# A change to a kernel

A Trainium2 kernel in raw Bass. Each change is traced through the code before it is run; then its result is given, and at the end why.

## The inputs

From the reference program:

~~~python
D_MODEL = 2048
BATCH = 1
SEQ = 256
DEPTH = 1
POOL_WIDTH = D_MODEL // 2
POOL_WINDOWS = (2, 4, 8, 16)
N_POOL_GROUPS = len(POOL_WINDOWS)
POOL_GROUP = POOL_WIDTH // N_POOL_GROUPS
N_Q_HEADS = 16
N_KV_HEADS = 4
GROUP = N_Q_HEADS // N_KV_HEADS
HEAD_DIM = D_MODEL // N_Q_HEADS
NSA_WIDTH = N_Q_HEADS * HEAD_DIM
KV_WIDTH = N_KV_HEADS * HEAD_DIM
CMP_BLOCK = 32
CMP_STRIDE = 16
CMP_HIDDEN = 2 * HEAD_DIM
SEL_BLOCK = 64
N_SEL = 16
WINDOW = 512
Q_BLOCK = 128
ROPE_THETA = 10000.0
EPS = 1e-6
NEG = -1e30
FORCE = 1e6
N_BRANCHES = 2
IN_SPLITS = (POOL_WIDTH, POOL_WIDTH, NSA_WIDTH, KV_WIDTH, KV_WIDTH, KV_WIDTH, KV_WIDTH,
             KV_WIDTH, KV_WIDTH, NSA_WIDTH, 3 * N_Q_HEADS)
D_IN = sum(IN_SPLITS)
CHUNK = 64
N_MEM = 256
N_BRANCH = 3
D_CONV = D_MODEL // 2
CONV_WIDTH = 31
ATTN_HEAD_DIM = 64
D_ATTN = D_MODEL // 2
N_ATTN_HEADS = D_ATTN // ATTN_HEAD_DIM
LEFT_CHUNKS = 8
BAND = LEFT_CHUNKS + 1
MAX_REL = 256
N_MEM_HEADS = 4
D_MEM = D_MODEL // 2
def setup_inputs(seed=0):
    out = dict(first_inputs(seed))
    for name, value in second_inputs(seed + 1).items():
        if name != "x":
            out[name + "_2"] = value
    return out
def setup_inputs(seed=0):
    import zlib
    import numpy as np
    out = dict(_drawn_inputs(seed))
    spreads = {}
    factors = {'cmp_pe_k': 8.0,
     'cmp_w1_k': 2.922,
     'cmp_w2_k': 2.794,
     'cmp_pe_v': 6.514,
     'b_merge': 8.0,
     'mem_norm_g_2': 8.0,
     'gate_b_2': 4.125,
     'conv_b_2': 14.578,
     'conv_ln_b_2': 29.385,
     'rel_bias_2': 25.253,
     'ffn_conv_b_2': 11.954,
     'conv_ln_g_2': 8.0,
     'ffn_norm_g_2': 4.615}
    for name, (base, spread) in spreads.items():
        noise = np.random.default_rng([zlib.crc32(name.encode()), seed]).standard_normal(out[name].shape)
        drawn = base * np.exp(spread * noise) if base else spread * noise
        out[name] = __import__('jax').numpy.asarray(drawn.astype(out[name].dtype))
    for name, factor in factors.items():
        out[name] = (out[name] * factor).astype(out[name].dtype)
    return out
~~~

## The kernel

This version passes the check below. Parts that the changes do not touch are left out, as marked.

~~~python
from contextlib import ExitStack
import numpy as np
import concourse.bass as bass
from concourse import mybir
F32 = mybir.dt.float32
F32R = mybir.dt.float32r
ALU = mybir.AluOpType
ACT = mybir.ActivationFunctionType
AX = mybir.AxisListType
P = 128
T = 256
D = 2048
KD = D // P
POOL_WIDTH = 1024
HEADS, KV_HEADS, HEAD_DIM = 16, 4, 128
KV_WIDTH = KV_HEADS * HEAD_DIM
CMP_BLOCK, CMP_STRIDE = 32, 16
N_CMP = (T - CMP_BLOCK) // CMP_STRIDE + 1
N_BLOCKS = KV_HEADS * N_CMP
N_GATES = 3 * HEADS
EPS = 1e-6
NEG = -1e30
D_CONV, CONV_WIDTH = 1024, 31
D_ATTN, A_HEADS, A_DIM, CHUNK, MAX_REL = 1024, 16, 64, 64, 256
N_MEM, M_HEADS, M_DIM = 256, 4, 256
D_FF = 5632
FFN_TAPS = 3
UNIT = 256
TILE_K = 8
WIDE, WIDE_K = 512, 4
C_UPOOL = 0
C_GPOOL = C_UPOOL + POOL_WIDTH
C_Q = C_GPOOL + POOL_WIDTH
C_KC = C_Q + D
C_VC = C_KC + KV_WIDTH
C_KS = C_VC + KV_WIDTH
C_VS = C_KS + KV_WIDTH
C_KW = C_VS + KV_WIDTH
C_VW = C_KW + KV_WIDTH
C_GNSA = C_VW + KV_WIDTH
# ... lines 41 to 46 left out
C2_QM = C2_V + D_ATTN
# ... lines 48 to 68 left out
        at, n = CONST_AT[name]
# ... lines 70 to 101 left out
SIGNALS = """
    w_hi w_lo w_lo_first tile
    h_sq h_ms norm_col h_apply h_hi h_lo
# ... lines 105 to 117 stand in the diff
    d_const0 d_const d_vec d_xin0 d_xin1 d_xin2 d_xin3 d_raw0 d_raw1 d_raw2 d_w2k d_w2v
# ... lines 119 to 121 left out
SLOTS = 3
# ... lines 123 to 127 left out
def two_blocks(nc, A, out):
    with ExitStack() as ctx:
        S = {name: ctx.enter_context(nc.semaphore(name)) for name in SIGNALS.split()}
# ... lines 131 to 135 left out
        def at(name, kb, shape, dt=F32):
            names[0] += 1
            size = 4 * int(np.prod(shape[1:]))
# ... lines 139 to 146 stand in the diff
        stats = at("stats", 206.25, [P, 128])
# ... lines 148 to 157 left out
        def halves(bank):
            return bank[:, :].rearrange("p (c t) -> p c t", c=2)
# ... lines 160 to 179 stand in the diff
        x_rows, out_rows = by_rows(A["x_rows"]), by_rows(out)
        x2_dram = nc.dram_tensor("x2_scratch", (P, 2 * D), F32).ap().rearrange("p (o n) -> p o n", o=2)
        wide_cols = lambda c: slice(c * WIDE, (c + 1) * WIDE)
        x_sb = at("x", RC, [P, KD, T])
# ... lines 184 to 197 stand in the diff
        kc_t = at("kc", 182.25, [P, KV_HEADS, 16])
# ... lines 199 to 201 left out
        w2_sb = [at("w2k", 190, [P, 2, HEAD_DIM]), at("w2v", 191, [P, 2, HEAD_DIM])]
# ... lines 203 to 209 stand in the diff
        pooled = [Split("pooled", 191.375, 193.375, 2, lambda k: ("pooled_lo", 1))]
# ... lines 211 to 219 left out
        x2_scaled = [at("x2_scaled", (168, 180)[i], [P, 2, WIDE]) for i in range(2)]
# ... lines 221 to 229 stand in the diff
        yc = Split("yc", RX, RX + 8, 8, lambda k: ("yc_lo", k // 2 + 1))
# ... lines 231 to 241 left out
        qm = at("q_mem", RA + 8, [P, 8, T])
# ... lines 243 to 257 left out
        units, tiles, FIRST, LAST = [], [], {}, {}
        uses = []
        def unit(name, i, w, rows, col, moving, form="channel", n=UNIT):
            nk = (rows[1] - rows[0]) // P
            view = (w.rearrange("p (k n) -> p k n", n=n) if form == "narrow"
                    else w[rows[0]:rows[1], col:col + n].rearrange("(k p) n -> p k n", p=P))
            step = {UNIT: TILE_K, WIDE: WIDE_K}.get(n, nk)
            FIRST[name, i] = len(tiles)
            for a in range(0, nk, step):
                tiles.append((view[:, a:min(a + step, nk), :], len(units), a))
            LAST[name, i] = len(tiles) - 1
            units.append((name, i, moving, form, n, len(uses)))
            uses.extend((len(units) - 1, o) for o in range(2 if n == WIDE or form == "joint" else 1))
        w_in, w_in2, rows = A["w_in"], A["w_in_2"], (0, D)
        w1 = [A["cmp_w1_" + s].rearrange("l d f -> (l d) f") for s in "kv"]
        for s, col in enumerate((C_KC, C_VC)):
# ... lines 274 to 280 stand in the diff
        unit("gates", 0, A["w_gates"], rows, 0, h, "narrow", N_GATES)
# ... lines 282 to 293 stand in the diff
                unit("mix", 3, A["pool_mix"][3], (0, UNIT), 0, pooled[3])
            unit("ya", c, A["w_pool_out"], (0, POOL_WIDTH), c * WIDE, ypool, "token", WIDE)
# ... lines 296 to 308 stand in the diff
            unit("glu_a", j, w_in2, rows, C2_A + j * UNIT, xn)
# ... lines 310 to 314 left out
        for u in range(2):
            unit("v2", u, w_in2, rows, C2_V + u * WIDE, xn, "token", WIDE)
# ... lines 317 to 323 stand in the diff
        for c in range(4):
# ... lines 325 to 332 left out
        before = [("h_ms", 0), ("h_std", 0), ("split", 0), ("h_apply", 0), ("split", 1), ("h_apply", 1), ("split", 2),
                  ("h_apply", 2), ("h_apply", 3)]
        beside = [[] for _ in range(N_TILES)]
        def place(tile, name, i):
            beside[tile].append((name, i))
        for s, t in enumerate((LAST["raw", 1], LAST["cmp", 0])):
# ... lines 339 to 341 left out
            c = LAST["cmp", s]
# ... lines 343 to 348 stand in the diff
            t = LAST["rope", 11] + 4 * hd
# ... lines 350 to 391 left out
        steps = []
# ... lines 393 to 430 left out
        def lo_ready(t):
# ... lines 432 to 437 stand in the diff
            return 2 * n + o + 1 if n < 4 else 8 + 2 * (2 * (n - 4) + o + 1)
        def released(u, o):
            name, i = units[u][:2]
# ... lines 441 to 464 stand in the diff
        def turned(c, j):
# ... lines 466 to 469 left out
        def wide_bank(name, i, o):
            u = units[[u[:2] for u in units].index((name, i))]
            return main[(u[5] + o) % 3], ("tile", tile_done(name, i)) if o else ("half", wide.index((name, i)) + 1)
        block = ctx.enter_context(nc.Block())
# ... lines 474 to 479 stand in the diff
            for j in range(4):
                e.dma_start(x_sb[:, 4 * j:4 * j + 4, :], xT[:, 4 * j:4 * j + 4, :]).then_inc(S[f"d_xin{j}"], 16)
            e.dma_start(vecs, A["vecs"]).then_inc(S["d_vec"], 16)
# ... lines 483 to 495 left out
        def _(e):
            held = {}
            def chunk_there(moving, k):
                name, v = moving.made(k)
                if held.get(name, 0) < v:
                    e.wait_ge(S[name], v)
                    held[name] = v
            def three(dst, first, a, b, c, d):
                e.matmul(dst, a, b, start=first, stop=True, skip_group_check=True)
                e.matmul(dst, a, d, start=False, stop=True, skip_group_check=True)
                return e.matmul(dst, c, b, start=False, stop=True, skip_group_check=True)
            def work(t):
                _, u, a = tiles[t]
                name, i, mv, form, n, use = units[u]
                bank = main[use % 3]
                src, hi, lo = parts_of(t)
                nk = src.shape[1]
# ... lines 513 to 520 left out
                    return
# ... lines 522 to 544 stand in the diff
                    bank, tok = main[(use + o) % 3], slice(o * P, (o + 1) * P)
# ... lines 546 to 555 left out
            def joint_work(t, name, i, mv, use, hi, lo, nk, a):
                for o in range(2):
                    bank, cols = main[(use + o) % 3], slice(o * P, (o + 1) * P)
                    if o and a == 0:
                        for sig, v in released(*uses[use - 2]):
# ... lines 561 to 567 stand in the diff
                    elif t == LAST[name, i]:
                        m.then_inc(S["half"], 1)
            def h_ms(_):
# ... lines 571 to 719 left out
            def h2_val(hd):
# ... lines 721 to 726 left out
                else:
                    e.wait_ge(S["turned_lo"], 2 * KD)
# ... lines 729 to 739 stand in the diff
                        x = e.matmul(SA[:, qt * T:(qt + 1) * T], qm[:, 2 * m + i, qt * P:(qt + 1) * P], k_mem[:, 2 * m + i, :],
# ... lines 741 to 752 left out
            def hm_val(m):
                e.wait_ge(S["hm_pt"], m + 1)
# ... lines 755 to 761 stand in the diff
# ... lines 762 to 764 left out
            steps = {"h_ms": h_ms, "hid": hid_turn, "kc_mm": kc_mm, "vc_mm": vc_mm, "gate_turn": gate_turn, "h1_score": h1_score,
# ... lines 766 to 776 left out
            for o in range(2):
                for t in range(N_TILES - SLOTS, N_TILES):
                    _, u, a = tiles[t]
                    name, i, mv, form, n, use = units[u]
                    src, hi, lo = parts_of(t)
# ... lines 782 to 784 left out
        def _(e):
            def split(t):
                src, hi, _ = parts_of(t)
                e.wait_ge(S[f"d_raw{t % SLOTS}"], 16 * (t // SLOTS + 1))
                if t >= SLOTS:
                    e.wait_ge(S["tile"], t - SLOTS + 1)
                e.activation(hi, src, ACT.Copy).then_inc(S["w_hi"], 1)
            def preload_sqrt(_):
# ... lines 793 to 804 stand in the diff
                    e.wait_ge(S[full], count)
                    e.activation(dst[:, o, :], bank[:, :], ACT.Copy).then_inc(S[sig], 1)
            def v_out(i):
                wide_out("v_tok", i, (v_sel, v_win)[i], "v_tok")
# ... lines 809 to 827 stand in the diff
                e.activation(pooled[g].hi, pu, ACT.Copy).then_inc(S["pooled_hi"], 1)
            def mix_out(g, z):
                if g == 0:
                    e.wait_ge(S["tile"], tile_done("cmp", 1))
                e.wait_ge(S["mix_dve"], 2 * g + 2)
                e.activation(pair(ypool.hi, g), pp[0], ACT.Copy).then_inc(S["ypool_hi"], 1)
            def gate0_out(c):
                for o in range(2):
                    e.wait_ge(S["g0_add"], 2 * c + o + 1)
                    e.activation(th1[:, o, :], th1[:, o, :], ACT.Tanh, scale=0.5).then_inc(S["g0_tanh"], 1)
            def gate1_out(c):
                for o in range(2):
# ... lines 840 to 851 stand in the diff
                    e.activation(pair(of.hi, 2 * c + b), turned_bank(c, b), ACT.Copy).then_inc(S["turned_hi"], 2)
# ... lines 853 to 857 left out
            def m2_hi(c):
                if c == 0:
# ... lines 860 to 868 stand in the diff
                    e.wait_ge(S["glu_done"], j)
                e.activation(a_buf, z, ACT.Copy, scale=0.5).then_inc(S["a_copy"], 1)
            def g_out(j, z):
# ... lines 872 to 878 left out
            def k2_out(u, z):
                e.copy(pair(k2, u), z).then_inc(S["qkv2"], 1)
            def v2_out(u):
                wide_out("v2", u, v2[:, :, u * WIDE:(u + 1) * WIDE], "qkv2")
            def gt_out(n):
# ... lines 884 to 893 stand in the diff
                    e.wait_ge(S[full], count)
# ... lines 895 to 897 left out
            def ff_taps(n):
                j, which = n // 2, n % 2
                dst = (fv, fg)[which][j % 2]
# ... lines 901 to 904 left out
                for i in range(2):
                    m = e.activation(dst[:, i, :], fz[which][:, i, :], ACT.Identity, bias=vec("ffn_b", k0 + i),
                                     scale=vec("ffn_w", (k0 + i) * FFN_TAPS + 2))
# ... lines 908 to 1185 left out
            for t in range(N_TILES):
# ... lines 1187 to 1189 left out
                if t == LAST[name, i] and name in evac:
                    if (name, i) in wide:
                        evac[name](i)
                    else:
                        bank, full = bank_of(name, i)
# ... lines 1195 to 1200 left out
        def _(e):
            def split(t):
                src, hi, lo = parts_of(t)
                if t < SLOTS:
                    return
                e.wait_ge(S["w_hi"], t + 1)
                e.tensor_tensor(lo, src, hi.bitcast(F32), ALU.subtract).then_inc(S["w_lo"], 1)
# ... lines 1208 to 1214 stand in the diff
                sin = const("sin").unsqueeze(1).broadcast_to([P, 2, T])
# ... lines 1216 to 1242 stand in the diff
                        e.wait_ge(S["up_dve"], n)
                    e.tensor_tensor(dst[:, :, d:], src[:, :, d:], src[:, :, :T - d], ALU.add).then_inc(S["up_dve"], 1)
                    e.tensor_copy(dst[:, :, 0:d], src[:, :, 0:d]).then_inc(S["up_dve"], 1)
                    n += 2
                    src = dst
                rc = const("rcnt")[:, 16 * g:16 * g + 16].unsqueeze(1).broadcast_to([P, 2, 16])
                e.wait_ge(S["up_dve"], n)
                e.tensor_tensor(src[:, :, 0:16], src[:, :, 0:16], rc, ALU.mult).then_inc(S["up_dve"], 1)
                e.scalar_tensor_tensor(pu[:, :, 16:], src[:, :, 16:], 1.0 / w, pu[:, :, 16:], ALU.mult, ALU.subtract).then_inc(S["up_dve"], 1)
                e.wait_ge(S["up_dve"], n + 1)
                e.tensor_tensor(pu[:, :, 0:16], src[:, :, 0:16], pu[:, :, 0:16], ALU.subtract).then_inc(S["up_dve"], 1)
# ... lines 1254 to 1259 stand in the diff
                    k = 2 * g + c
                    e.scalar_tensor_tensor(pp[0][:, c, :], z[:, c, :], vec("pool_scale", k), pgate[:, k, :], ALU.mult,
                                           ALU.mult).then_inc(S["mix_dve"], 1)
# ... lines 1263 to 1272 left out
            def gate1_out(c):
                e.wait_ge(S["d_gate"], 32 * 5)
# ... lines 1275 to 1282 stand in the diff
                e.wait_ge(S["h1_out"], 2 * c + 2)
                e.tensor_tensor(o, o, th, ALU.mult).then_inc(S["gn_dve"], 1)
# ... lines 1285 to 1299 left out
                    e.tensor_tensor(pair(of.lo, 2 * c + b), turned_bank(c, b), v, ALU.subtract).then_inc(S["turned_lo"], 2)
# ... lines 1301 to 1322 left out
                    e.tensor_tensor(th2[:, o, :], wide_full("gt", n, o), th2[:, o, :], ALU.add).then_inc(S["gt_add"], 1)
# ... lines 1324 to 1330 left out
                        e.scalar_tensor_tensor(m, th, 1.0, z, ALU.add, ALU.mult).then_inc(S["y_dve"], 1)
                    else:
                        e.scalar_tensor_tensor(th, th, 1.0, z, ALU.add, ALU.mult).then_inc(S["y_dve"], 1)
                        e.wait_ge(S["y_dve"], y_count(n, o) - 1)
                        e.scalar_tensor_tensor(m, m, 0.5 if br == 1 else 1.0, th, ALU.mult, ALU.add).then_inc(S["y_dve"], 1)
# ... lines 1336 to 1338 left out
                    e.scalar_tensor_tensor(hres[:, o, wide_cols(c)], wide_full("wo", c, o), 0.5, x2r[c % 2][:, o, :], ALU.mult,
                                           ALU.add).then_inc(S["h_done"], 1)
# ... lines 1341 to 1347 left out
                    e.tensor_tensor(fz[n % 2][:, o, :], wide_bank("ff", n, o)[0][:, 0:T], fr[n % 2][:, o, :],
                                    ALU.add).then_inc(S["ff_add"], 1)
# ... lines 1350 to 1373 left out
            def row_rstd_of(n, rows_, squares, before_):
                e.wait_ge(S["row_sq"], squares)
                e.tensor_reduce(row_sum[n][:, rows_], row_sums[n][:, rows_, :], AX.X, ALU.add).then_inc(S["tn_sum"], 1)
                e.wait_ge(S["tn_std"], before_ + 1)
# ... lines 1378 to 1384 stand in the diff
                for j in range(8):
# ... lines 1386 to 1390 left out
                        e.tensor_tensor(pair(x_squares, j), pair(x_sb, j), pair(x_sb, j), ALU.mult).then_inc(S["h_ms"], 1)
                        n += 1
                        e.wait_ge(S["h_ms"], n)
                    e.tensor_tensor(a, a, b, ALU.add).then_inc(S["h_ms"], 1)
                    n += 1
            def h_std(_):
# ... lines 1397 to 1535 left out
                e.tensor_reduce(sumsq, cy.rearrange("p k t -> p t k"), AX.X, ALU.add).then_inc(S["cv_sum"], 1)
# ... lines 1537 to 1541 left out
                    e.scalar_tensor_tensor(v, mean, -1.0 / D_CONV, v, ALU.mult, ALU.add).then_inc(S["cv_center"], 1)
            def cv_sum2(_):
                e.wait_ge(S["cv_sq"], 1)
                e.tensor_reduce(sumsq, glu[:, :, 0:T].rearrange("p k t -> p t k"), AX.X, ALU.add).then_inc(S["cv_sum"], 1)
# ... lines 1546 to 1551 left out
                    e.tensor_tensor(v, v, rstd.unsqueeze(1).broadcast_to([P, 4, T]), ALU.mult).then_inc(S["cv_scale"], 1)
# ... lines 1553 to 1555 left out
                e.scalar_tensor_tensor(v, ln_tmp[j % 2], 1.0, v, ALU.add, ALU.mult).then_inc(S["cv_silu"], 1)
# ... lines 1557 to 1623 left out
            def fn_gain(c):
                if c == 0:
                    e.wait_ge(S["d_gain"], 16 * 5)
                for o in range(2):
# ... lines 1628 to 1634 stand in the diff
                     "h2_prob": h2_prob, "ao_split": ao_lo, "hm_score": hm_soft, "hm_val": mo_lo, "hn_split": hn_lo, "merged_split": merged_lo, "m2_split": m2_lo,
# ... lines 1636 to 1654 left out
        def _(e):
# ... lines 1656 to 1676 left out
                    e.tensor_tensor(pair(mn.lo, j), msq[j % 4], pair(mn.hi, j).bitcast(F32), ALU.subtract).then_inc(S["mn_lo"], 1)
# ... lines 1678 to 1688 left out
            def ff_out(n):
# ... lines 1690 to 1692 left out
                e.wait_ge(S["ff_add"], 2 * n + 2)
# ... lines 1694 to 1702 stand in the diff
            for t in range(N_TILES):
# ... lines 1704 to 1718 left out
    parts = {
        "norm_w": chunks(layer("norm_w")), "pool_scale": chunks(layer("pool_scale")),
        "pe_k": layer("cmp_pe_k").T, "pe_v": layer("cmp_pe_v").T,
        "mix_norm": chunks(layer("mix_norm_g_2")), "mem_norm": chunks(layer("mem_norm_g_2")),
        "conv_w": taps(layer("conv_w_2")), "conv_b": chunks(layer("conv_b_2")),
        "ln_g": chunks(layer("conv_ln_g_2")), "ln_b": chunks(layer("conv_ln_b_2")),
# ... lines 1725 to 1750 left out
~~~

## The check

Each version is built for the chip and then run in the instruction-level simulator with its race detector on. The run must end, and the outputs must be finite and agree with the reference within bounds. A version can fail by a data race, a semaphore race, a deadlock, NaN or inf, wrong values, a read of memory that it has not written, or a refusal by the build. The simulator fills memory that was never written with NaN and refuses most reads of bytes that still belong to an earlier tile.

## Change 1, to the kernel above

~~~diff
--- before.py
+++ after.py
@@ -105,13 +105,13 @@
     raw rope_swap rope_dve v_tok half kb_add kb_pad kb_hi kb_lo cmp_tanh cmp_rows cmp_turn hid w2_mm kc_sw kc_dve vc
     gate_tanh gate_rows gate_turn gate6
     h1_score h1_mask h1_exp h1_coef h1_p h1_flip h1_pt_act h1_pt_dve h1_val h1_out
-    gp_tanh gp_done up_copy up_dve pooled_hi pooled_lo mix_dve ypool_hi ypool_lo
+    gp_tanh gp_done up_dve pooled_hi pooled_lo mix_dve ypool_hi ypool_lo
     g0_add g0_tanh ya_done g1_add g1_tanh gn_tanh gn_dve o_hi o_lo yb_dve x1_done
     std rstd nm_sq nm_add nm_apply mn_hi mn_lo turn row_sq tn_sum tn_std tn_rstd x2_done x2_scaled turned_hi turned_lo
     mkv a_copy gl_tanh glu_done glu_pad qkv2
-    cv_first cv_tap cv_sum cv_center cv_sq cv_scale cv_gain cv_tanh cv_silu yc_hi yc_lo
+    right joined cv_first cv_tap cv_sum cv_center cv_sq cv_scale cv_gain cv_tanh cv_silu yc_hi yc_lo
     h2_bias h2_score h2_mask h2_exp h2_prob h2_flip h2_pt h2_val h2_out
-    gt_add gt_tanh y_dve qm ao_hi ao_lo
+    gt_add gt_tanh y_dve ao_hi ao_lo
     hm_score hm_max hm_exp hm_prob hm_flip hm_pt hm_val hm_out mo_hi mo_lo
     h_done ff_right ff_add ff_z ff_id ff_tap ff_tanh ff_gate gated_hi gated_lo down
     fn_gain fn_out_dve fn_out_act
@@ -139,8 +139,8 @@
             assert kb * KB + size <= ARENA, (name, kb, size)
             return nc.alloc_sbuf_tensor_at(f"{name}_{names[0]}", shape, dt, offset=base + int(kb * KB)).ap()
         raw = [at("w_raw", 8 * i, [P, TILE_K * UNIT]) for i in range(SLOTS)]
-        w_hi = [at("w_hi", 24 + 8 * i, [P, TILE_K * UNIT], F32R) for i in range(SLOTS)]
-        w_lo = [at("w_lo", 48 + 8 * i, [P, TILE_K * UNIT], F32R) for i in range(SLOTS)]
+        w_parts = [at("w_parts", 24 + 16 * i, [P, 2, TILE_K * UNIT], F32R) for i in range(SLOTS)]
+        w_hi, w_lo = ([w[:, i, :] for w in w_parts] for i in range(2))
         RB, RA, RC, RD, RX = 72, 104, 136, 152, 168
         vecs = at("vecs", 195.5, [P, NVEC])
         consts = at("consts", 199.5, [P, NCONST])
@@ -160,20 +160,33 @@
         def pair(x, j):
             return x[:, 2 * j:2 * j + 2, :]
         class Split:
-            def __init__(self, name, kb_hi, kb_lo, nk, made, n=T, pad=0):
-                self.flat_hi = at(name + "_hi", kb_hi, [P, nk * n + pad], F32R)
-                self.flat_lo = at(name + "_lo", kb_lo, [P, nk * n + pad], F32R)
-                self.hi, self.lo = (f[:, 0:nk * n].rearrange("p (k n) -> p k n", n=n) for f in (self.flat_hi, self.flat_lo))
+            def __init__(self, name, kb_hi, kb_lo, nk, made):
+                self.hi, self.lo = at(name + "_hi", kb_hi, [P, nk, T], F32R), at(name + "_lo", kb_lo, [P, nk, T], F32R)
                 self.made = made
             def counted(self, made):
                 again = Split.__new__(Split)
-                again.flat_hi, again.flat_lo, again.hi, again.lo, again.made = self.flat_hi, self.flat_lo, self.hi, self.lo, made
+                again.hi, again.lo, again.made = self.hi, self.lo, made
                 return again
+        class Stacked:
+            def __init__(self, name, kb, nk, n, made):
+                self.both = at(name, kb, [P, nk, P], F32R)
+                self.hi, self.lo = self.both[:, :, 0:n], self.both[:, :, 64:64 + n]
+                self.unused = [self.both[:, :, n:64], self.both[:, :, 64 + n:P]]
+                self.made = made
+        class Whole:
+            def __init__(self, name, kb, nk, made):
+                self.both = at(name, kb, [P, 2, nk, T], F32R)
+                self.hi, self.lo = self.both[:, 0, :, :], self.both[:, 1, :, :]
+                self.made = made
+            def parts(self, k):
+                return self.both[:, :, k, :]
         class Joint:
             def __init__(self, name, kb, nk, made):
                 self.both = at(name, kb, [P, nk, 2 * T], F32R)
                 self.hi, self.lo = self.both[:, :, 0:T], self.both[:, :, T:]
                 self.made = made
+            def parts(self, k):
+                return halves(self.both[:, k, :])
         chunked = lambda ap: ap.rearrange("(k p) t -> p k t", p=P)
         xT, memT = chunked(A["x"]), chunked(A["mem"])
         by_rows = lambda ap: ap.rearrange("(o p) n -> p o n", p=P)
@@ -184,14 +197,13 @@
         x_squares = at("x_squares", RA, [P, KD, T])
         sq = [at("sq", 184 + 2 * i, [P, 2, T]) for i in range(2)]
         sumsq, rstd = at("sumsq", 188, [P, T]), at("rstd", 189, [P, T])
-        h = Split("h", RA, RA + 16, KD, lambda k: ("h_lo", k // 2 + 1))
+        h = Whole("h", RA, KD, lambda k: ("h_lo", k // 2 + 1))
         q1 = at("q", RB, [P, HEADS, T])
         k_sel, k_win = at("k_sel", RB + 16, [P, KV_HEADS, T]), at("k_win", RB + 20, [P, KV_HEADS, T])
         v_sel, v_win = at("v_sel", RB + 24, [P, 2, KV_WIDTH]), at("v_win", RB + 28, [P, 2, KV_WIDTH])
         raw_c = [at("kc_raw", RC, [P, KV_HEADS, T]), at("vc_raw", RC + 4, [P, KV_HEADS, T])]
         kb = at("kb", RC + 8, [P, CMP_BLOCK, N_BLOCKS])
-        kbs = [Split("kb", RD, RD + 8, CMP_BLOCK, lambda k: ("kb_lo", min(k + 2, CMP_BLOCK - 1) // 8 + 1), N_BLOCKS, P - N_BLOCKS)]
-        kbs.append(kbs[0].counted(lambda k: ("kb_lo", 5 + min(k + 2, CMP_BLOCK - 1) // 8)))
+        kbs = [Stacked("kb", RD, CMP_BLOCK, N_BLOCKS, lambda k, s=s: ("kb_lo", 4 * s + k // 8 + 1)) for s in range(2)]
         evac_tmp = [at("evac_tmp", 168 + 2 * i, [P, 2, T]) for i in range(2)]
         s_buf = [at("scores", 172 + 3.125 * i, [P, 800]) for i in range(2)]
         pt_buf = at("pT", 178.25, [P, 1024])
@@ -203,7 +215,12 @@
         kc_raw2, kc_sw = at("kc2", 192, [P, KV_HEADS, N_CMP]), at("kcsw", 192.25, [P, KV_HEADS, N_CMP])
         hid_rows = at("hid_rows", 192.5, [N_BLOCKS, T])
         gate_rows = at("gate_rows", 193.5, [N_GATES, T])
+        gate_part = at("gate_part", 172, [N_GATES, T])
         cmp_th = at("cmp_tanh", 194.5, [N_BLOCKS, T])
+        rights = {"rope": at("right", 186, [P, 2, T]), "gpool": at("right", RC + 8, [P, 2, T]), "mk": at("right", RC + 14, [P, 2, T]),
+                  "qm": at("right", RA + 24, [P, 2, T])}
+        rights["upool"], rights["gnsa"] = rights["gpool"], rights["rope"]
+        gn_z = [at("gate_nsa", 190 + 2 * i, [P, 2, T]) for i in range(2)]
         pgate = at("pool_gate", RC, [P, 8, T])
         pu = at("pool_u", 185.375, [P, 2, T])
         pp = [at("pool_sum", 187.375 + 2 * i, [P, 2, T]) for i in range(2)]
@@ -221,9 +238,9 @@
         mtmp = [at("merge_tmp", 172 + 4 * i, [P, 2, WIDE]) for i in range(2)]
         msq = [*sq, at("mem_normed", 192, [P, 2, T]), at("mem_normed", 199.5 + 264 * 4 / KB, [P, 2, T])]
         mem_sb = at("mem", RC, [P, KD, T])
-        mn = Split("mn", RA, RA + 16, KD, lambda k: ("mn_lo", k // 2 + 1))
+        mn = Whole("mn", RA, KD, lambda k: ("mn_lo", k // 2 + 1))
         x1 = at("x1", RD, [P, 2, D])
-        xn = Split("xn", RB, RB + 16, KD, lambda k: ("turned_lo", KD + k + 1))
+        xn = Whole("xn", RB, KD, lambda k: ("turned_lo", KD + k + 1))
         k_mem, v_mem = at("k_mem", RC, [P, 8, T]), at("v_mem", RC + 8, [P, 2, D_ATTN])
         glu = at("glu", RD, [P, 8, PAD + T])
         cy = at("conv_y", RA + 24, [P, 8, T])
@@ -274,7 +291,7 @@
             for u in range(2):
                 unit("raw", 2 * s + u, w_in, rows, col + u * UNIT, h)
         for i in range(4):
-            unit("rope", i, w_in, rows, (C_KS, C_KW)[i // 2] + i % 2 * UNIT, h)
+            unit("rope", i, w_in, rows, (C_KS, C_KW)[i // 2] + i % 2 * UNIT, h, "joint")
         unit("cmp", 0, w1[0], (0, CMP_BLOCK * HEAD_DIM), 0, kbs[0], "blocks")
         for i in range(2):
             unit("v_tok", i, w_in, rows, (C_VS, C_VW)[i], h, "token", WIDE)
@@ -282,12 +299,12 @@
         for u in range(8):
             if u == 1:
                 unit("cmp", 1, w1[1], (0, CMP_BLOCK * HEAD_DIM), 0, kbs[1], "blocks")
-            unit("rope", 4 + u, w_in, rows, C_Q + u * UNIT, h)
+            unit("rope", 4 + u, w_in, rows, C_Q + u * UNIT, h, "joint")
         for j in range(4):
-            unit("gpool", j, w_in, rows, C_GPOOL + j * UNIT, h)
+            unit("gpool", j, w_in, rows, C_GPOOL + j * UNIT, h, "joint")
             if j >= 1:
                 unit("mix", j - 1, A["pool_mix"][j - 1], (0, UNIT), 0, pooled[j - 1])
-            unit("upool", j, w_in, rows, C_UPOOL + j * UNIT, h)
+            unit("upool", j, w_in, rows, C_UPOOL + j * UNIT, h, "joint")
         for c in range(4):
             unit("gate0", c, A["w_merge"], rows, c * WIDE, h, "token", WIDE)
             if c == 0:
@@ -296,13 +313,13 @@
         for c in range(4):
             unit("gate1", c, A["w_merge"], rows, D + c * WIDE, h, "token", WIDE)
         for c in range(8):
-            unit("gnsa", c, w_in, rows, C_GNSA + c * UNIT, h)
+            unit("gnsa", c, w_in, rows, C_GNSA + c * UNIT, h, "joint")
         for c in range(4):
             unit("yb", c, A["w_nsa_out"], rows, c * WIDE, o_split, "token", WIDE)
         for c in range(4):
             unit("wout", c, A["w_out"], rows, c * WIDE, merged, "token", WIDE)
         for u in range(4):
-            unit("mk", u, A["w_mem_kv"], rows, u * UNIT, mn)
+            unit("mk", u, A["w_mem_kv"], rows, u * UNIT, mn, "joint")
         for u in range(2):
             unit("mv", u, A["w_mem_kv"], rows, D_ATTN + u * WIDE, mn, "token", WIDE)
         for j in range(4):
@@ -317,7 +334,7 @@
         for br, (w, moving) in enumerate(((A["w_conv_out"], yc), (A["w_attn_out"], ao), (A["w_mem_out"], mo))):
             if br == 1:
                 for u in range(4):
-                    unit("qm", u, w_in2, rows, C2_QM + u * UNIT, xn)
+                    unit("qm", u, w_in2, rows, C2_QM + u * UNIT, xn, "joint")
             for c in range(4):
                 unit("gt", 4 * br + c, w_in2, rows, C2_GATES + br * D + c * WIDE, xn, "token", WIDE)
                 unit("y", 4 * br + c, w, (0, 1024), c * WIDE, moving, "token", WIDE)
@@ -343,6 +360,8 @@
             place(c + 1, "hid", s)
             place(c + 2, "kc_mm" if s == 0 else "vc_mm", 0)
             place(c + 3, "kc" if s == 0 else "vc", 0)
+        for i in range(12):
+            place(LAST["rope", i] + 1, "rope_turn", i)
         place(LAST["gates", 0] + 1, "gate_turn", 0)
         place(LAST["gates", 0] + 2, "gate_place", 0)
         for hd in range(HEADS):
@@ -432,6 +451,9 @@
             return ("w_lo_first", t + 1) if t < SLOTS else ("w_lo", t - SLOTS + 1)
         def tile_done(name, i):
             return LAST[name, i] + 1
+        SUMS = [u[:2] for u in units if u[3] in ("joint", "blocks", "narrow") and u[0] != "ff"]
+        def joined(name, i):
+            return 2 * SUMS.index((name, i)) + 2
         def up_base(g):
             return sum(2 * (f + 1) + 3 for f in range(g))
         def y_count(n, o=1):
@@ -441,24 +463,21 @@
             if name == "v_tok":
                 return [("v_tok", 2 * i + o + 1)]
             if name == "mv":
-                return [("mkv", 2 * i + o + 5)]
+                return [("mkv", 2 * i + o + 1)]
             if name == "v2":
                 return [("qkv2", 2 * i + o + 9)]
             if name in ("ff", "wout", "wo", "down", "gate0", "ya", "gate1", "gt"):
                 return [({"ff": "ff_add", "wout": "x1_done", "wo": "h_done", "down": "down", "gate0": "g0_add", "ya": "ya_done",
                           "gate1": "g1_add", "gt": "gt_add"}[name], 2 * i + o + 1)]
-            if name == "rope":
-                return [("rope_swap", i + 1), ("rope_dve", 3 * i + 1)]
+            if (name, i) in SUMS:
+                return [("joined", joined(name, i) - (2 if name in ("cmp", "gates") else 1) + o)]
             if name == "y":
                 return [("y_dve", y_count(i, o) - (1 if i >= 4 else 0))]
             if name == "yb":
                 return [("yb_dve", 4 * i + 2 * o + 1)]
             return [{
-                "raw": ("raw", i + 1), "cmp": ("cmp_rows", i + 1), "gates": ("gate_tanh", 1),
-                "gpool": ("gp_done", i + 1), "upool": ("up_copy", i + 1), "mix": ("mix_dve", 2 * i + 2),
-                "gnsa": ("gn_dve", 2 * i + 1), "mk": ("mkv", i + 1),
+                "raw": ("raw", i + 1), "mix": ("mix_dve", 2 * i + 2),
                 "glu_a": ("a_copy", i + 1), "glu_g": ("gl_tanh", i + 1), "q2": ("qkv2", i + 1), "k2": ("qkv2", i + 5),
-                "qm": ("qm", i + 1),
             }[name]]
         def bank_of(name, i):
             return main[units[[u[:2] for u in units].index((name, i))][5] % 3], tile_done(name, i)
@@ -474,6 +493,9 @@
         def parts_of(t):
             src = tiles[t][0]
             nk, n = src.shape[1], src.shape[2]
+            if n == N_GATES:
+                both = w_hi[t % SLOTS][:, 0:nk * P].rearrange("p (k n) -> p k n", n=P)
+                return [raw[t % SLOTS][:, 0:nk * n].rearrange("p (k n) -> p k n", n=n), both[:, :, 0:n], both[:, :, 64:64 + n]]
             return [buf[t % SLOTS][:, 0:nk * n].rearrange("p (k n) -> p k n", n=n) for buf in (raw, w_hi, w_lo)]
         @block.sync
         def _(e):
@@ -522,23 +544,24 @@
                 if form == "joint":
                     joint_work(t, name, i, mv, use, hi, lo, nk, a)
                     return
-                for o in range(1 if form in ("blocks", "narrow") else 2):
+                if form in ("blocks", "narrow"):
+                    for kk in range(nk):
+                        k = a + kk
+                        chunk_there(mv, k)
+                        if form == "blocks":
+                            rows_, cols_ = mv.both[:, k, :], w_parts[t % SLOTS][:, :, kk * n:(kk + 1) * n]
+                        else:
+                            rows_, cols_ = w_hi[t % SLOTS][:, kk * P:(kk + 1) * P], mv.parts(k)
+                        m = e.matmul(halves(bank), rows_, cols_, start=k == 0, stop=True, skip_group_check=True)
+                    m.then_inc(S["tile"], 1)
+                    return
+                for o in range(2):
                     for kk in range(nk):
                         k = a + kk
                         first = a == 0 and o == 0 and kk == 0
                         chunk_there(mv, k)
-                        if form == "channel":
-                            cols = slice(o * P, (o + 1) * P)
-                            m = three(bank[:, o * T:(o + 1) * T], first, hi[:, kk, cols], mv.hi[:, k, :], lo[:, kk, cols], mv.lo[:, k, :])
-                        elif form == "token":
-                            tok = slice(o * P, (o + 1) * P)
-                            m = three(bank[:, o * T:o * T + n], first, mv.hi[:, k, tok], hi[:, kk, 0:n], mv.lo[:, k, tok], lo[:, kk, 0:n])
-                        elif form == "blocks":
-                            w = slice(k * N_BLOCKS, k * N_BLOCKS + P)
-                            m = three(bank[:, 0:T], first, mv.flat_hi[:, w], hi[:, kk, :], mv.flat_lo[:, w], lo[:, kk, :])
-                        else:
-                            w = slice(kk * n, kk * n + P)
-                            m = three(bank[:, 0:T], first, w_hi[t % SLOTS][:, w], mv.hi[:, k, :], w_lo[t % SLOTS][:, w], mv.lo[:, k, :])
+                        cols = slice(o * P, (o + 1) * P)
+                        m = three(bank[:, o * T:(o + 1) * T], first, hi[:, kk, cols], mv.hi[:, k, :], lo[:, kk, cols], mv.lo[:, k, :])
                 m.then_inc(S["tile"], 1)
             def wide_work(t, name, i, mv, use, hi, lo, nk, a, both=(0, 1)):
                 for o in both:
@@ -561,7 +584,8 @@
                             e.wait_ge(S[sig], v)
                     for kk in range(nk):
                         chunk_there(mv, a + kk)
-                        e.matmul(bank[:, :], hi[:, kk, cols], mv.both[:, a + kk, :], start=a + kk == 0, stop=True, skip_group_check=True)
+                        e.matmul(halves(bank), hi[:, kk, cols], mv.parts(a + kk), start=a + kk == 0, stop=True, skip_group_check=True)
+                    for kk in range(nk):
                         m = e.matmul(bank[:, T:], lo[:, kk, cols], mv.hi[:, a + kk, :], start=False, stop=True, skip_group_check=True)
                     if o:
                         m.then_inc(S["tile"], 1)
@@ -729,11 +753,11 @@
                 e.matmul(OB[r:r + 64, 0:T], v2[:, 0, c], pt[:, 0:T], start=True, stop=False, skip_group_check=True)
                 e.matmul(OB[r:r + 64, P:T], v2[:, 1, c], pt[:, T:], start=False, stop=True, skip_group_check=True).then_inc(S["h2_val"], 1)
             def hm_score(m):
-                e.wait_ge(S["qm"], m + 1)
+                e.wait_ge(S["joined"], joined("qm", m))
                 if m:
                     e.wait_ge(S["hm_exp"], m)
                 else:
-                    e.wait_ge(S["mkv"], 4)
+                    e.wait_ge(S["joined"], joined("mk", 3))
                     e.wait_ge(S["h2_mask"], 3 * A_HEADS)
                 for qt in range(2):
                     for i in range(2):
@@ -755,7 +779,7 @@
                 if m:
                     e.wait_ge(S["hm_out"], m)
                 else:
-                    e.wait_ge(S["mkv"], 8)
+                    e.wait_ge(S["mkv"], 4)
                     e.wait_ge(S["h2_out"], A_HEADS)
                 for i in range(2):
                     for kt in range(2):
@@ -793,12 +817,24 @@
                 e.activation(stats[:, 120:121], eps, ACT.Sqrt)
             def raw_out(i, z):
                 e.activation(pair(raw_c[i // 2], i % 2), z, ACT.Copy).then_inc(S["raw"], 1)
-            def rope_out(i, z):
-                sw = evac_tmp[i % 2]
+            def right_out(name, i):
+                n = SUMS.index((name, i))
+                for o in range(2):
+                    bank, (full, count) = wide_bank(name, i, o)
+                    e.wait_ge(S[full], count)
+                    if n:
+                        e.wait_ge(S["joined"], 2 * n)
+                    e.copy(rights[name][:, o, :], bank[:, T:]).then_inc(S["right"], 1)
+            def rope_out(i):
+                sw, x = evac_tmp[i % 2], pair((k_sel, k_win)[i // 2], i % 2) if i < 4 else pair(q1, i - 4)
+                if i == 0:
+                    e.wait_ge(S["h_lo"], 8)
+                right_out("rope", i)
                 if i >= 2:
                     e.wait_ge(S["rope_dve"], 3 * (i - 1))
-                e.copy(sw[0:64, :, :], z[64:128, :, :])
-                e.copy(sw[64:128, :, :], z[0:64, :, :]).then_inc(S["rope_swap"], 1)
+                e.wait_ge(S["joined"], joined("rope", i))
+                e.copy(sw[0:64, :, :], x[64:128, :, :])
+                e.copy(sw[64:128, :, :], x[0:64, :, :]).then_inc(S["rope_swap"], 1)
             def wide_out(name, i, dst, sig):
                 for o in range(2):
                     bank, (full, count) = wide_bank(name, i, o)
@@ -809,19 +845,28 @@
             def cmp_out(i, z):
                 if i:
                     e.wait_ge(S["cmp_rows"], i)
-                e.activation(cmp_th, z[0:N_BLOCKS, 0, :], ACT.Tanh, scale=0.5).then_inc(S["cmp_tanh"], 1)
+                    e.wait_ge(S["cmp_turn"], i)
+                e.copy(hid_rows, z[0:N_BLOCKS, 1, :]).then_inc(S["right"], 1)
+                e.copy(cmp_th, z[64:64 + N_BLOCKS, 0, :]).then_inc(S["right"], 1)
+                e.wait_ge(S["joined"], joined("cmp", i))
+                e.activation(cmp_th, hid_rows, ACT.Tanh, scale=0.5).then_inc(S["cmp_tanh"], 1)
             def gates_out(i, z):
-                e.activation(gate_rows, z[0:N_GATES, 0, :], ACT.Tanh, scale=0.5).then_inc(S["gate_tanh"], 1)
-            def gpool_out(j, z):
+                e.copy(gate_rows, z[0:N_GATES, 1, :]).then_inc(S["right"], 1)
+                e.copy(gate_part, z[64:64 + N_GATES, 0, :]).then_inc(S["right"], 1)
+                e.wait_ge(S["joined"], joined("gates", 0))
+                e.activation(gate_rows, gate_rows, ACT.Tanh, scale=0.5).then_inc(S["gate_tanh"], 1)
+            def gpool_out(j):
+                if j == 0:
+                    e.wait_ge(S["kb_lo"], 8)
+                right_out("gpool", j)
                 if j < 2:
                     e.wait_ge(S["rope_dve"], 36)
                 else:
                     e.wait_ge(S["gp_done"], j - 1)
-                e.activation(evac_tmp[j % 2], z, ACT.Tanh, scale=0.5).then_inc(S["gp_tanh"], 1)
-            def upool_out(g, z):
-                if g:
-                    e.wait_ge(S["pooled_lo"], g)
-                e.copy(pu, z).then_inc(S["up_copy"], 1)
+                e.wait_ge(S["joined"], joined("gpool", j))
+                e.activation(evac_tmp[j % 2], pair(pgate, j), ACT.Tanh, scale=0.5).then_inc(S["gp_tanh"], 1)
+            def upool_out(g):
+                right_out("upool", g)
                 e.wait_ge(S["up_dve"], up_base(g + 1))
                 if g:
                     e.wait_ge(S["tile"], tile_done("mix", g - 1))
@@ -840,12 +885,16 @@
                     v = gm1[:, o, wide_cols(c)]
                     e.wait_ge(S["g1_add"], 2 * c + o + 1)
                     e.activation(v, v, ACT.Tanh, scale=0.5).then_inc(S["g1_tanh"], 1)
-            def gnsa_out(c, z):
+            def gnsa_out(c):
+                if c == 0:
+                    e.wait_ge(S["ypool_lo"], 4)
+                right_out("gnsa", c)
                 if c < 2:
                     e.wait_ge(S["ya_done"], 8)
                 else:
                     e.wait_ge(S["gn_dve"], 2 * (c - 1))
-                e.activation(evac_tmp[c % 2], z, ACT.Tanh, scale=0.5).then_inc(S["gn_tanh"], 1)
+                e.wait_ge(S["joined"], joined("gnsa", c))
+                e.activation(evac_tmp[c % 2], gn_z[c % 2], ACT.Tanh, scale=0.5).then_inc(S["gn_tanh"], 1)
             def pair_hi(of, c, group):
                 e.wait_ge(S["turn"], group + 1)
                 for b in range(2):
@@ -860,9 +909,13 @@
                     e.wait_ge(S["mo_lo"], 4)
                     e.wait_ge(S["tile"], tile_done("y", 7))
                 pair_hi(m2_split, c, 8 + c)
-            def mk_out(u, z):
-                e.activation(pair(k_mem, u), z, ACT.Copy).then_inc(S["mkv"], 1)
+            def mk_out(u):
+                if u == 0:
+                    e.wait_ge(S["nm_apply"], 16)
+                right_out("mk", u)
             def mv_out(u):
+                if u == 0:
+                    e.wait_ge(S["joined"], joined("mk", 3))
                 wide_out("mv", u, v_mem[:, :, u * WIDE:(u + 1) * WIDE], "mkv")
             def a_out(j, z):
                 if j:
@@ -884,10 +937,10 @@
                 for o in range(2):
                     e.wait_ge(S["gt_add"], 2 * n + o + 1)
                     e.activation(th2[:, o, :], th2[:, o, :], ACT.Tanh, scale=0.5).then_inc(S["gt_tanh"], 1)
-            def qm_out(u, z):
+            def qm_out(u):
                 if u == 0:
-                    e.wait_ge(S["h2_val"], A_HEADS)
-                e.copy(pair(qm, u), z).then_inc(S["qm"], 1)
+                    e.wait_ge(S["yc_lo"], 4)
+                right_out("qm", u)
             def ff_out(n):
                 for o in range(2):
                     bank, (full, count) = wide_bank("ff", n, o)
@@ -1208,7 +1261,18 @@
             def lo_part(of, j, src, hi_sig, lo_sig, count):
                 e.wait_ge(S[hi_sig], count)
                 e.tensor_tensor(pair(of.lo, j), src, pair(of.hi, j).bitcast(F32), ALU.subtract).then_inc(S[lo_sig], 1)
-            def rope_out(i, z):
+            def join(name, i, dst):
+                for o in range(2):
+                    e.wait_ge(S["right"], joined(name, i) - 1 + o)
+                    e.tensor_tensor(dst[:, o, :], wide_bank(name, i, o)[0][:, 0:T], rights[name][:, o, :], ALU.add).then_inc(S["joined"], 1)
+            def join_rows(name, i, z, dst, low, n):
+                e.wait_ge(S["right"], joined(name, i))
+                e.tensor_tensor(dst, z[0:n, 0, :], dst, ALU.add).then_inc(S["joined"], 1)
+                e.wait_ge(S["joined"], joined(name, i) - 1)
+                e.tensor_tensor(dst, dst, low, ALU.add).then_inc(S["joined"], 1)
+            def rope_out(i):
+                join("rope", i, pair((k_sel, k_win)[i // 2], i % 2) if i < 4 else pair(q1, i - 4))
+            def rope_turn(i):
                 dst = pair((k_sel, k_win)[i // 2], i % 2) if i < 4 else pair(q1, i - 4)
                 sw = evac_tmp[i % 2]
                 cos = const("cos").unsqueeze(1).broadcast_to([P, 2, T])
@@ -1216,27 +1280,31 @@
                 e.wait_ge(S["rope_swap"], i + 1)
                 if i == 0:
                     e.wait_ge(S["d_const"], 16)
-                e.tensor_tensor(dst, z, cos, ALU.mult).then_inc(S["rope_dve"], 1)
+                e.tensor_tensor(dst, dst, cos, ALU.mult).then_inc(S["rope_dve"], 1)
                 e.tensor_tensor(sw, sw, sin, ALU.mult).then_inc(S["rope_dve"], 1)
                 e.wait_ge(S["rope_dve"], 3 * i + 2)
                 e.tensor_tensor(dst, dst, sw, ALU.add).then_inc(S["rope_dve"], 1)
             def cmp_out(i, z):
+                join_rows("cmp", i, z, hid_rows, cmp_th, N_BLOCKS)
                 e.wait_ge(S["cmp_tanh"], i + 1)
-                if i:
-                    e.wait_ge(S["cmp_turn"], 1)
-                e.scalar_tensor_tensor(hid_rows, cmp_th, 1.0, z[0:N_BLOCKS, 0, :], ALU.add, ALU.mult).then_inc(S["cmp_rows"], 1)
+                e.scalar_tensor_tensor(hid_rows, cmp_th, 1.0, hid_rows, ALU.add, ALU.mult).then_inc(S["cmp_rows"], 1)
             def gates_out(i, z):
+                join_rows("gates", i, z, gate_rows, gate_part, N_GATES)
                 e.wait_ge(S["gate_tanh"], 1)
                 e.tensor_scalar(gate_rows, gate_rows, 0.5, 0.5, ALU.mult, ALU.add).then_inc(S["gate_rows"], 1)
-            def gpool_out(j, z):
-                e.wait_ge(S["gp_tanh"], j + 1)
+            def gpool_out(j):
                 if j == 0:
                     e.wait_ge(S["kb_add"], 2 * CMP_BLOCK)
-                e.scalar_tensor_tensor(pair(pgate, j), evac_tmp[j % 2], 1.0, z, ALU.add, ALU.mult).then_inc(S["gp_done"], 1)
-            def upool_out(g, z):
+                join("gpool", j, pair(pgate, j))
+                e.wait_ge(S["gp_tanh"], j + 1)
+                e.scalar_tensor_tensor(pair(pgate, j), evac_tmp[j % 2], 1.0, pair(pgate, j), ALU.add, ALU.mult).then_inc(S["gp_done"], 1)
+            def upool_out(g):
                 w, n = 2 << g, up_base(g)
                 src = pu
-                e.wait_ge(S["up_copy"], g + 1)
+                if g:
+                    e.wait_ge(S["pooled_lo"], g)
+                join("upool", g, pu)
+                e.wait_ge(S["joined"], joined("upool", g))
                 for i in range(g + 1):
                     d, dst = 1 << i, pp[i % 2]
                     if i:
@@ -1254,6 +1322,14 @@
                 e.wait_ge(S["up_dve"], n + 3)
                 e.wait_ge(S["pooled_hi"], g + 1)
                 e.tensor_tensor(pooled[g].lo, pu, pooled[g].hi.bitcast(F32), ALU.subtract).then_inc(S["pooled_lo"], 1)
+            def mk_out(u):
+                if u == 0:
+                    e.wait_ge(S["nm_apply"], 16)
+                join("mk", u, pair(k_mem, u))
+            def qm_out(u):
+                if u == 0:
+                    e.wait_ge(S["h2_val"], A_HEADS)
+                join("qm", u, pair(qm, u))
             def mix_out(g, z):
                 e.wait_ge(S["tile"], tile_done("mix", g))
                 for c in range(2):
@@ -1275,8 +1351,14 @@
                 for o in range(2):
                     v = gm1[:, o, wide_cols(c)]
                     e.tensor_tensor(v, wide_full("gate1", c, o), v, ALU.add).then_inc(S["g1_add"], 1)
-            def gnsa_out(c, z):
-                th, o = evac_tmp[c % 2], pair(q1, c)
+            def gnsa_out(c):
+                th, z, o = evac_tmp[c % 2], gn_z[c % 2], pair(q1, c)
+                if c == 0:
+                    e.wait_ge(S["tile"], tile_done("mix", 3))
+                    e.wait_ge(S["ypool_lo"], 4)
+                if c >= 2:
+                    e.wait_ge(S["gn_dve"], 2 * (c - 1))
+                join("gnsa", c, z)
                 e.wait_ge(S["gn_tanh"], c + 1)
                 e.scalar_tensor_tensor(th, th, 1.0, z, ALU.add, ALU.mult).then_inc(S["gn_dve"], 1)
                 e.wait_ge(S["gn_dve"], 2 * c + 1)
@@ -1378,7 +1460,7 @@
                 e.reciprocal(row_rstd[n][:, rows_], row_std[n][:, rows_]).then_inc(S["tn_rstd"], 1)
             evac = {"rope": rope_out, "cmp": cmp_out, "gates": gates_out, "gpool": gpool_out, "upool": upool_out, "mix": mix_out,
                     "gate0": gate0_out, "ya": ya_out, "gate1": gate1_out, "gnsa": gnsa_out, "yb": yb_out, "wout": wout_out,
-                    "glu_g": g_out, "gt": gt_out, "y": y_out, "wo": wo_out,
+                    "glu_g": g_out, "gt": gt_out, "y": y_out, "wo": wo_out, "mk": mk_out, "qm": qm_out,
                     "ff": ff_out, "down": down_out}
             def h_ms(_):
                 n = 0
@@ -1628,7 +1710,7 @@
                     v = hres[:, o, wide_cols(c)]
                     e.wait_ge(S["row_sq"], 24 + 2 * c + o + 1)
                     e.tensor_tensor(v, v, gain_2[c], ALU.mult).then_inc(S["fn_gain"], 1)
-            steps = {"split": split, "h_ms": h_ms, "h_std": h_std, "h_apply": h_apply, "kb_split": kb_split, "kc": kc,
+            steps = {"split": split, "h_ms": h_ms, "h_std": h_std, "h_apply": h_apply, "kb_split": kb_split, "kc": kc, "rope_turn": rope_turn,
                      "gate_place": gate_place, "h1_mask": h1_mask, "h1_coef": h1_coef, "h1_pt": h1_pt, "o_split": o_lo, "nm_ms": nm_ms,
                      "nm_std": nm_std, "nm_apply": nm_apply, "cv_taps": cv_taps, "cv_sum": cv_sum, "cv_center": cv_center,
                      "cv_sum2": cv_sum2, "cv_std": cv_std, "cv_silu": cv_silu, "cv_silu2": cv_silu2, "h2_score": h2_mask,
@@ -1694,9 +1776,8 @@
                 e.tensor_tensor(z, z, rstd.unsqueeze(1).broadcast_to([P, 2, T]), ALU.mult).then_inc(S["ff_z"], 1)
             steps = {"split": split, "kb_add": kb_add, "h1_coef": h1_coef, "mn_split": nm_apply, "glu_pad": glu_pad,
                      "h2_bias": h2_bias}
-            pad_from = CMP_BLOCK * N_BLOCKS
-            e.memset(kbs[0].flat_hi[:, pad_from:].bitcast(F32), 0.0).then_inc(S["kb_pad"], 1)
-            e.memset(kbs[0].flat_lo[:, pad_from:].bitcast(F32), 0.0).then_inc(S["kb_pad"], 1)
+            for v in kbs[0].unused:
+                e.memset(v.bitcast(F32), 0.0).then_inc(S["kb_pad"], 1)
             for name, i in before:
                 if name in steps:
                     steps[name](i)
~~~

### Trace

1. The hunks in order.
- Signals: `up_copy` and `qm` go; `right` and `joined` arrive.
- Weights: `w_parts` at 24 + 16i KiB, `[P, 2, 2048]`, with `w_hi` and `w_lo` as its halves.
- Classes `Stacked`, `Whole` and `Joint.parts`; `h`, `mn`, `xn` and `kbs` change class.
- New `gate_part`, `rights` and `gn_z`.
- Units rope, gpool, upool, gnsa, mk and qm become "joint".
- New step `rope_turn`; new `SUMS`, `joined`, `released`; `parts_of` for gates.
- PE: one matmul per chunk for blocks and narrow; joint reordered; the waits of `hm_score` and `hm_val`.
- ACT: `right_out` copies. DVE: `join`, `join_rows`, `rope_turn`. Pool: the pad memsets.

2. Arithmetic of joint. `e.matmul(halves(bank), hi[...], mv.parts(k), start=a + kk == 0)`: for `Whole`, `parts` is `both[:, :, k, :]`, `[P, 2, 256]`, against 512 fp32 of output, one 2 KiB bank. The left half gets hi·hi, the right half hi·lo. The second loop adds lo·hi into `bank[:, T:]` without start, onto bits already set. The start matmul clears only its own bank, and o=0 and o=1 use different banks of `main`. Left plus right is the old three-term sum.

3. Blocks. The stationary operand is `mv.both[:, k, :]`, 128 columns, hi in 0:60 and lo in 64:124. The moving operand is `w_parts[...][:, :, kk*256:(kk+1)*256]`. Rows 0:60 hold hi·hi left and hi·lo right; rows 64:124 left hold lo·hi. ACT copies `z[0:60, 1]` to `hid_rows` and `z[64:124, 0]` to `cmp_th`; DVE adds both. Columns 60:64 and 124:128: are they written? The memsets on `kbs[0].unused` cover them, and both `Stacked` objects lie at 152 KiB, 16 KiB long, ending at RX = 168. Two increments of `kb_pad` remain.

4. Narrow. `w_hi[...][:, 0:2048]` is seen as 16 x 128, hi at 0:48 and lo at 64:112. Columns 48:64 and 112:128 are unwritten for this tile; are they NaN? The tiles before are `v_tok`, 4 x 512 = 2048 columns, so the slot has finite old weights, and they land only in unread output rows. The lo write by DVE waits `w_hi >= t+1`, and that ACT write itself waited for tile t-3, so PE has left the slot.

5. Counts. `SUMS` is in unit order; each entry gives two `right` on ACT and two `joined` on DVE. Entry 0 (rope 0): `joined` = 2, the joins wait `right` 1 and 2. Entry 4 (cmp 0): 10, `join_rows` waits `right >= 10`. One engine raises each semaphore, so the meaning of a value is fixed. The mix units are not in `SUMS` and touch neither.

6. PSUM collision between ACT and DVE? The Trainium skill's PSUM page says two engines in one bank and quadrant at once raise an error, reads included. `join` reads the bank only after `right` for that o; ACT then goes to the other bank. PE's half 1 goes to another bank too. The second right copy waits only `2 * n`, so it can overlap join 0, in different banks.

7. `released` for cmp and gates: `joined - 2 + 0`. For cmp 0 that is 8, the value before its own first join, which still reads the bank. Can PE overwrite it? Cmp 0 has use k, v_tok 0 has k+1 and k+2, v_tok 1 begins at k+3, tile c+5. PE runs `hid` at tile c+1, which turns `hid_rows`; its wait is in lines left out, but it must follow `cmp_rows`, which DVE raises after both joins. Gates: `gate_turn` is at G+1, reuse is cmp 1 at G+3, after rope 4's two tiles. Cmp 1: `hid` at c+1, reuse by rope 6 at c+3. The weak release is covered by an earlier wait in each case.

8. Rope. ACT copies right, waits `joined(rope, i)`, swaps from the joined tile, raises `rope_swap`. DVE's `rope_turn(i)` at LAST+1 waits `rope_swap >= i+1`, so `dst` is not overwritten while ACT reads it. i=2: ACT waits `rope_dve` 3, reached at rope 0's turn, earlier. i=11: the turn comes one tile after; gpool 0 ends two tiles after and waits 36. Step `rope_turn` is placed ahead of the head loop, so it precedes head steps in the same tile. Does `h1_score` of head 0 sit early enough to deadlock? Its offset is left out; nothing printed shows a cycle.

9. New buffers. `rights["rope"]` 186–188 lies over `sq[1]`; ACT waits `h_lo` 8. `gpool` right, 144–146, lies over `kb`; ACT waits `kb_lo` 8. DVE takes over writing `pu`, 185.375–187.375, after `rope_turn(11)`, which waited `rope_swap` 12, raised by ACT behind its wait on `joined(rope, 11)`; it also waits `pooled_lo >= g`. `gn_z`, 190–194, lies over `pp[1]`, `pooled` and `gate_rows`; DVE waits mix 3's tile and `ypool_lo` 4. The mk right, 150–152, lies over `mem_sb` and `v_mem`; `nm_apply` 16 comes before, and `mv_out` waits `joined(mk, 3)`. The qm right, 128–130, lies over `cy`; ACT waits `yc_lo` 4. `gate_part`, 172–173, is beyond `evac_tmp` (168–172) and precedes the scores. Other tenants there, and the total of `nm_apply`, stand in left-out lines.

10. Same-engine reads after writes: the VectorE page says these need a semaphore. `join_rows` waits `joined - 1` before its second add. `upool_out` waits `joined` before `pu`. gpool and gnsa wait the tanh, which waited `joined`. `cmp_out` waits `cmp_tanh`, likewise. In `gnsa_out`, trip c=2 waits `gn_dve` 2, so `gn_z[0]` has been read by both engines.

11. Removed waits. `mkv` now counts only mv: two units of two, and `hm_val` waits 4; `released` gives 2i+o+1. The `hm_score` wait becomes `joined(mk, 3)` and `joined(qm, m)`. All "token" units have n=512 and go through `wide_work`, so dropping that branch loses nothing.

12. Forecast: no fault is met on the printed lines. The riskiest access is the reuse of the cmp and gates banks under a release one count low; the `hid` and `gate_turn` steps on PE's own queue close it. What remains is tenancy of the new right buffers in unseen lines. A pass is expected.

Verdict before the run: it passes the check (chance of passing: 76 in 100).

### Result

The version read memory that it had not written, or went out of bounds.

~~~text
RuntimeError: Attempt to read data for sbuf tensor kb_26_74 (id: 32) accessed memory that's potentially conflicting with
  - kb_25_73 (line 140, 
~~~

## Trying a fix

The message refuses a read of `kb_26_74` (id 32) because its bytes may belong to `kb_25_73`; the text is cut after "line 140,". Both go through `at`, and each `Stacked` of `kbs` now allocates its own tensor at `RD`, so they are likely `kbs[1]` and `kbs[0]`. The Pool memsets write only `kbs[0].unused`. For cmp 1 the matmul reads `mv.both[:, k, :]`, all 128 columns. Columns 60:64 and 124:128 still belong to the first tensor. The line with `for s in range(2)` set this off by replacing `counted`, which shared the two tensors. A repair can restore that sharing with the second counts. A second memset would need ordering between cmp 0's reads and cmp 1, and would still leave the columns that `kb_split` writes through `kbs[0]` in both passes. `rights` already shares its tensors.

~~~diff
--- before.py
+++ after.py
@@ -204,5 +204,7 @@
         raw_c = [at("kc_raw", RC, [P, KV_HEADS, T]), at("vc_raw", RC + 4, [P, KV_HEADS, T])]
         kb = at("kb", RC + 8, [P, CMP_BLOCK, N_BLOCKS])
-        kbs = [Stacked("kb", RD, CMP_BLOCK, N_BLOCKS, lambda k, s=s: ("kb_lo", 4 * s + k // 8 + 1)) for s in range(2)]
+        kbs = [Stacked("kb", RD, CMP_BLOCK, N_BLOCKS, lambda k: ("kb_lo", k // 8 + 1))]
+        kbs.append(Split.counted(kbs[0], lambda k: ("kb_lo", 5 + k // 8)))
+        kbs[1].both = kbs[0].both
         evac_tmp = [at("evac_tmp", 168 + 2 * i, [P, 2, T]) for i in range(2)]
         s_buf = [at("scores", 172 + 3.125 * i, [P, 800]) for i in range(2)]
~~~

`Split.counted` carries over `hi` and `lo`, and the added line carries over `both`, so both cmp units view one tensor. The Pool zeroed its unused columns once, and each split rewrites the others. The thresholds stay 1 to 4 and 5 to 8, and no space or increment is added. The remaining risk is a second fault that this refusal hid: the tenancy of the right buffers, `gate_part` and `gn_z` rests partly on left-out lines. A pass is more likely than not. Chance of passing: 77 in 100.

The patched version passed the check.

The run bears out the cause: with one tensor behind both `kbs` entries the refusal is gone, and no second fault shows, though the check does not reach the chip (not run there). By the printed code the patch moves no address, write or wait, so it quiets the check while the program does the same as before. It gives up nothing of the change. That the two names in the message are the `kbs` entries was partly a guess at left-out allocations; the passing run supports it.

## Why change 1 failed

The rule that decides the case comes from the check's description: most reads are refused where the bytes still belong to an earlier tile, and here each allocation counts as a tile of its own, even at the same address. Zeros written through `kbs[0]` therefore do not count for a read through `kbs[1]`.

Before the change, `kbs[0].counted(...)` gave both passes the same two tensors, so the pad written once served both.

By the printed code a chip would find the same zeros there, and the pad columns reach only output rows 60:64 and 124:128, which `cmp_out` does not read. Only the checker objects (chip not run).

The trace in hindsight. Step 3 went wrong. It asked whether columns 60:64 and 124:128 are written and answered "The memsets on `kbs[0].unused` cover them, and both `Stacked` objects lie at 152 KiB". It took a shared address as shared ownership. Following `kbs[1].both` back to its writers would have settled it: the printed pad memsets name `kbs[0]` alone. The removed line with `.counted` was the hint that the same allocations had served both passes.

Step 12 then ranked the bank release of cmp and gates as the riskiest access. That release value, 8 for cmp 0 where its own first join raises 9, also stands in the patched version, which passes. The riskiest new access was the full-width stationary read of the second `Stacked`. The other counts rechecked, such as `joined` 10 for cmp 0 in step 5 and the reuse distances in step 7, hold.

To carry over. When a change replaces a shared view with a constructor that allocates at a fixed address, follow every column each object reads, padding included, to a write made through that same tensor.
